# A change to a kernel

A Trainium2 kernel in raw Bass. Each change is traced through the code before it is run; then its result is given, and at the end why.

## The inputs

From the reference program:

~~~python
D_MODEL = 2048
BATCH = 1
SEQ = 256
DEPTH = 1
PLE_DIM = 256
GDN_HEADS = 8
GDN_DK = 128
GDN_DV = 128
GDN_CONV = 4
GDN_CHUNK = 64
MOBA_HEADS = 8
MOBA_DH = 128
MOBA_BLOCK = 256
MOBA_TOPK = 3
MOBA_Q_BLOCK = 64
D_FF = -(-8 * D_MODEL // (3 * 256)) * 256
RMS_EPS = 1e-6
GDN_QK_W = GDN_HEADS * GDN_DK
GDN_V_W = GDN_HEADS * GDN_DV
MOBA_W = MOBA_HEADS * MOBA_DH
MIX_W = GDN_V_W + MOBA_W
IN_SPLITS = (GDN_QK_W, GDN_QK_W, GDN_V_W, GDN_V_W, GDN_HEADS, GDN_HEADS, MOBA_W, MOBA_W, MOBA_W)
IN_W = sum(IN_SPLITS)
CONV_W = 2 * GDN_QK_W + GDN_V_W
kernel_name = "hybrid_gdn_moba_parallel_heads"
_drawn_inputs = setup_inputs
def setup_inputs(seed: int = 0) -> dict:
    key = jax.random.key(seed)
    ks = jax.random.split(key, 20)
    f32 = jnp.float32
    nrm = lambda k, shape, s: jax.random.normal(k, shape, f32) * s
    gain = lambda k, shape: 1.0 + 0.02 * jax.random.normal(k, shape, f32)
    dt = jnp.exp(jax.random.uniform(ks[6], (DEPTH, GDN_HEADS), f32, np.log(1e-3), np.log(1e-1)))
    return {
        "x": jax.random.normal(ks[0], (BATCH, SEQ, D_MODEL), f32),
        "p": jax.random.normal(ks[1], (DEPTH, BATCH, SEQ, PLE_DIM), f32),
        "attn_norm": gain(ks[2], (DEPTH, D_MODEL)),
        "w_in": nrm(ks[3], (DEPTH, D_MODEL, IN_W), D_MODEL ** -0.5),
        "conv_w": nrm(ks[4], (DEPTH, CONV_W, GDN_CONV), GDN_CONV ** -0.5),
        "A_log": jnp.log(jax.random.uniform(ks[5], (DEPTH, GDN_HEADS), f32, 1.0, 16.0)),
        "dt_bias": dt + jnp.log(-jnp.expm1(-dt)),
        "gdn_norm": gain(ks[7], (DEPTH, GDN_DV)),
        "q_norm": gain(ks[8], (DEPTH, MOBA_DH)),
        "k_norm": gain(ks[9], (DEPTH, MOBA_DH)),
        "w_o": nrm(ks[10], (DEPTH, MIX_W, D_MODEL), MIX_W ** -0.5),
        "ffn_norm": gain(ks[11], (DEPTH, D_MODEL)),
        "w_gate": nrm(ks[12], (DEPTH, D_MODEL, D_FF), D_MODEL ** -0.5),
        "w_up": nrm(ks[13], (DEPTH, D_MODEL, D_FF), D_MODEL ** -0.5),
        "w_down": nrm(ks[14], (DEPTH, D_FF, D_MODEL), D_FF ** -0.5),
        "ple_norm": gain(ks[15], (DEPTH, D_MODEL)),
        "w_ple_gate": nrm(ks[16], (DEPTH, D_MODEL, D_MODEL), D_MODEL ** -0.5),
        "w_ple_proj": nrm(ks[17], (DEPTH, PLE_DIM, D_MODEL), PLE_DIM ** -0.5),
    }
def setup_inputs(seed=0):
    import zlib
    import numpy as np
    out = dict(_drawn_inputs(seed))
    spreads = {}
    factors = {'attn_norm': 4.014,
     'gdn_norm': 7.059,
     'q_norm': 8.0,
     'k_norm': 8.0,
     'ffn_norm': 12.793,
     'ple_norm': 200.0,
     'p': 8.0,
     'w_ple_gate': 8.0,
     'w_ple_proj': 8.0}
    for name, (base, spread) in spreads.items():
        noise = np.random.default_rng([zlib.crc32(name.encode()), seed]).standard_normal(out[name].shape)
        drawn = base * np.exp(spread * noise) if base else spread * noise
        out[name] = __import__('jax').numpy.asarray(drawn.astype(out[name].dtype))
    for name, factor in factors.items():
        out[name] = (out[name] * factor).astype(out[name].dtype)
    return out
~~~

## The kernel

This version passes the check below. Parts that the changes do not touch are left out, as marked.

~~~python
from contextlib import ExitStack
import concourse.bass as bass
from concourse import mybir
ALU = mybir.AluOpType
ACT = mybir.ActivationFunctionType
AX_X = mybir.AxisListType.X
F32 = mybir.dt.float32
F32R = mybir.dt.float32r
P = 128
TOK = 256
NT = TOK // P
D = 2048
KT = D // P
CB = 512
FF = 5632
HEADS = 8
HG = 4
PLE = 256
CONV = 4
EPS = 1e-6
BANKS = 4
RING = 4
KU = 2
LEAD = 3
CHAN = 3 * HEADS
C_Z, C_BA, C_MOBA = 3 * HEADS * P, 4 * HEADS * P, 4 * HEADS * P + 2 * HEADS
LEVELS = 7
NEG = -1e30
UPB = KT // KU
U_QKV, B_QKV = 0, 0
U_Z, B_Z = U_QKV + 6 * UPB, 6
U_MIX, B_MIX = U_Z + 2 * UPB, 8
U_WO, B_WO = U_MIX + 6 * UPB, 14
FF_A, FF_B = 6, 5
U_GUA, B_GUA = U_WO + 4 * UPB, 18
U_DA, B_DA = U_GUA + FF_A * 2 * UPB, B_GUA + 2 * FF_A
U_GUB, B_GUB = U_DA + 4 * (FF_A * 4 // KU), B_DA + 4
U_DB, B_DB = U_GUB + FF_B * 2 * UPB, B_GUB + 2 * FF_B
U_PP, B_PP = U_DB + 4 * (FF_B * 4 // KU), B_DB + 4
U_PG, B_PG = U_PP + 4, B_PP + 4
UNITS = U_PG + 4 * UPB
assert not any(u % RING for u in (U_QKV, U_Z, U_MIX, U_WO, U_GUA, U_DA, U_GUB, U_DB, U_PP, U_PG))
QKV_BLOCKS = [(kind, half) for half in range(2) for kind in range(3)]
H2 = P // 2
SPLIT_STEPS = {f"{n}{l}" for n in "YZ" for l in range(1, LEVELS - 1)}
TWO_BANKS = SPLIT_STEPS | {"ct"}
LATER = {"c1": "ct", "c0": "ct", "cs": "ct", "cm": "ct", "o_s": "o", "o_n": "o", "m_sq": "mT", "m_n": "mT", "sx": "sc", "sn": "sc"}
def chunk_steps(b):
    steps = ["q_tok", "k_tok", "gcrow", "v_tok", "rest", "gramQ", "gramA", "rest"]
    for l in range(1, LEVELS - 1):
        steps += [f"Y{l}", f"Z{l}"]
    steps += [f"TT{LEVELS - 2}", f"Y{LEVELS - 1}", "ZT"]
    if b % 2:
        steps += ["ks", "u", "qs", "o", "rest", "o_s", "rest", "o_n", "rest", "ogT"]
    else:
        steps += ["u", "S", "o", "rest", "o_s", "rest", "rest", "o_n", "rest", "ogT"]
    return [(s, b) for s in steps]
def plan():
    first = [("gains", 0), ("x", 0), ("x", 1)]
    gates = {U_QKV + UPB: ("baT", 0), U_QKV + 2 * UPB + 1: ("ba", 0), U_QKV + 2 * UPB + 5: ("gc", 0)}
    at = {u: [[], []] for u in range(UNITS)}
# ... lines 62 to 65 left out
    for n in range(6):
# ... lines 67 to 71 left out
        at[u + 3][1].append(("cm", n))
    at[U_WO + 20][1].append(("p", 0))
    chains = [chunk_steps(0) + chunk_steps(2), chunk_steps(1) + chunk_steps(3)]
    done = [0, 0]
    lag = 2
    m_units = [U_MIX + (1 + j) * UPB + 2 + t for j in range(4) for t in range(NT)]
    conv_units = [U_QKV + n * UPB + j for n in range(4, 7) for j in range(4)]
    for u in range(U_QKV + 3 * UPB + 4, U_WO - 1):
        steps = []
        for c in (1, 0):
            ready = done[c] < len(chains[c]) and (c == 0 or done[0] == len(chains[0]) or done[1] + lag <= done[0])
            if ready and chains[c][done[c]][0] == "rest":
                done[c] += 1
            elif ready and u not in m_units + conv_units:
                steps.insert(0 if steps and steps[0][0] == "gramA" else len(steps), chains[c][done[c]])
                done[c] += 1
        at[u][1] += steps
    assert done == [len(c) for c in chains]
    for j in range(4):
        for t in range(NT):
            u = U_MIX + (1 + j) * UPB + 2 + t
            at[u][1].append(("m_sq", 2 * j + t))
            at[u + 3][1].append(("m_n", 2 * j + t))
            at[u + 6][0].append(("mT", 2 * j + t))
    for i, u in enumerate((U_WO - 11, U_WO - 8, U_WO - 5, U_WO - 2)):
        for k in range(2):
            at[u][k].append(("sc", 2 * i + k))
            at[u + 1][k].append(("sx", 2 * i + k))
            at[u + 2][k].append(("sn", 2 * i + k))
            at[u + 4][k].append(("pT", 2 * i + k))
            at[u + 6][k].append(("pv", 2 * i + k))
    for n in range(4):
        for g in range(2):
            late = (U_PP + 1 + g, U_PP + 3)[n - 2] if n > 1 else 0
            at[U_WO + ((16, 18, 26)[n] if n < 3 else 33 + 2 * g)][g].append(("hA", 2 * n + g))
            at[late or U_DB + FF_B * 8 // KU + 3 + 2 * n][g if n != 2 else 0].append(("hB", 2 * n + g))
    order = first[:]
    for u in range(UNITS):
        order += ([gates[u]] if u in gates else []) + at[u][0] + at[u][1]
    position = {s: n for n, s in enumerate(order)}
    last_read, uses, banks = [-1] * BANKS, [0] * BANKS, {}
    for n, (s, b) in enumerate(order):
        if s not in LATER:
            for key in [(s, b)] + ([(s + "+", b)] if s in TWO_BANKS else []):
                i = BANKS - 1 if (s, b) == ("hA", UPB - 1) else last_read.index(min(last_read))
                banks[key] = i, uses[i]
                uses[i] += 1
                last_read[i] = position[{"ct": ("cs", b), "baT": ("ct", 1)}.get(s, (s, b))]
    banks.update({(s, b): banks[LATER[s], b] for s, b in order if s in LATER})
    return first, at, banks
X_PIECES = ((0, CB // 2), (CB // 2, CB), (CB, 2 * CB), (2 * CB, 3 * CB), (3 * CB, D))
X_PIECE_OF = (0, 1, 2, 2, 3, 3, 4, 4)
LAST_PIECES = ((0, 0, CB), (1, 0, CB // 2), (1, CB // 2, CB))
MIXED = (4, 5, 7)
PLAIN = [g for g in range(UPB) if g not in MIXED]
SEQ = ([("gate", g) for g in PLAIN[:4]] + [("gate", MIXED[0]), ("up", MIXED[0])] + [("gate", g) for g in PLAIN[4:]]
       + [("gate", MIXED[1]), ("up", MIXED[1])] + [("up", PLAIN[0])]
       + [("gate", MIXED[2]), ("up", MIXED[2])] + [("up", g) for g in PLAIN[1:]])
assert len(SEQ) == 2 * UPB
FIRST_SEQ = [("gate", g) for g in PLAIN]
for n, m in enumerate(MIXED):
    FIRST_SEQ += [("gate", m), ("up", m)] + [("up", g) for g in (PLAIN[n:n + 1] if n < len(MIXED) - 1 else PLAIN[n:])]
assert len(FIRST_SEQ) == 2 * UPB
def down_order(n):
    groups = n * 4 // KU
    mixed, plain = (groups - 2, groups - 1), range(groups - 2)
    seq = [(0, g) for g in plain]
    for q, g in enumerate(mixed):
        seq += [(0, g), (1, g)] + [(1, p) for p in (plain[2:] if q else plain[:2])]
    assert len(seq) == 2 * groups
    return seq, mixed, seq.index((1, mixed[-1]))
WO_MIXED = (2, 3)
WO_SEQS = [[(0, 0), (0, 1), (0, 4), (0, 5), (0, 6), (1, 0), (0, 7), (0, 2), (1, 2), (1, 1), (1, 4), (0, 3), (1, 3),
            (1, 5), (1, 6), (1, 7)]]
assert all(sorted(seq) == [(side, g) for side in range(2) for g in range(UPB)] for seq in WO_SEQS)
WO_SEQ = [(m, side, g) for m, seq in enumerate(WO_SEQS) for side, g in seq]
WO_END = [seq.index((1, WO_MIXED[-1])) for seq in WO_SEQS]
FORMS_AT = {U_WO: 0, U_WO + 2: 1}
MIX_WO, MIX_GUA = 0, len(WO_MIXED) * len(WO_SEQS)
MIX_DA = MIX_GUA + FF_A * len(MIXED)
MIX_GUB, MIX_DB = MIX_DA + 4, MIX_DA + 4 + FF_B * len(MIXED)
MIX_PG = MIX_DB + 4
SUMS = 8
PG_MIXED = (4, 5)
PG_PLAIN = [g for g in range(UPB) if g not in PG_MIXED]
PG_SEQ = [(0, g) for g in PG_PLAIN]
for n, m in enumerate(PG_MIXED):
    PG_SEQ += [(0, m), (1, m)] + [(1, g) for g in PG_PLAIN[3 * n:3 * n + 3]]
PG_END = PG_SEQ.index((1, PG_MIXED[-1]))
assert len(PG_SEQ) == 2 * UPB
def build(nc, A):
    FIRST, AT, BANK_OF = plan()
    with ExitStack() as ctx:
        place, home = [16512], {}
        def sb(name, shape, dtype=F32, at=None):
            size = 4
            for n in shape[1:]:
                size *= n
            where = place[0] if at is None else at
            if at is None:
                place[0] += (size + 31) // 32 * 32
            home[name] = where
            return nc.alloc_sbuf_tensor_at(name, shape, dtype, offset=where)
        def sem(name):
            return ctx.enter_context(nc.semaphore(name))
        def bank(name):
            return ctx.enter_context(nc.psum_tensor(name, [P, CB], F32))
# ... lines 179 to 184 left out
        KIB = 1024
# ... lines 186 to 192 left out
        G = [{n: sb(f"{n}{c}", [P, HG, P], at=mix + (40 + 12 * c + 2 * i) * KIB) for i, n in enumerate(names)}
# ... lines 194 to 208 left out
        baT = sb("baT", [4 * HEADS, TOK], at=mix + 27 * KIB)
        row_a = sb("row_a", [KT, P], at=mix + 28 * KIB)
        tap_rows = sb("tap_rows", [CHAN, P * CONV], at=mix + 16 * KIB)
# ... lines 212 to 248 left out
        ident = sb("ident", [P, P])
        ident_r = sb("ident_r", [P, P], F32R)
# ... lines 251 to 259 left out
        NROW = 3 * KT + 3
# ... lines 261 to 269 left out
        G_ATTN, G_FFN, G_PLE, G_GDN, G_Q, G_K = 0, KT, 2 * KT, 3 * KT, 3 * KT + 1, 3 * KT + 2
        G_QS, G_OG = NROW, NROW + 1
# ... lines 272 to 275 left out
        x_ms, x_rs = (sb(n, [P, NT]) for n in ("x_ms", "x_rs"))
        x_half = [sb(f"x_half{t}", [P, 2]) for t in range(NT)]
        q_ss, q_ms, k_ss, k_ms, k_len, k_inv, k_fac, o_ss, o_ms, o_rs = (
            [sb(f"{n}{c}", [P, HG]) for c in range(2)]
            for n in ("q_ss", "q_ms", "k_ss", "k_ms", "k_len", "k_inv", "k_fac", "o_ss", "o_ms", "o_rs"))
        m_ss, m_ms, m_rs = ([sb(f"{n}{t}", [P, HG]) for t in range(NT)] for n in ("m_ss", "m_ms", "m_rs"))
        nmax, psum_p, rsum = ([sb(f"{n}{i}", [P, 2]) for i in range(4)] for n in ("nmax", "psum_p", "rsum"))
        h_ss = [sb(f"h_ss{i}", [P, NT, 4]) for i in range(2)]
        h_s, h_ms, h_rs = ([sb(f"{n}{i}", [P, NT]) for i in range(2)] for n in ("h_s", "h_ms", "h_rs"))
        def words(name, shape):
            return sb(name + "_words", shape, F32R, at=home[name])
        h_r = words("h", [P, NT, D])
        p_in_r = words("p_in", [P, NT, PLE])
        ch_r = words("ch", [P, CHAN, TOK])
        gc_r = words("gc", [P, NT, HEADS])
        tq_r, mn_r, act_r = ([words(f"{n}{t}", [P, CB]) for t in range(NT)] for n in ("tq", "mn", "act_s"))
        pr_r = [words(f"pr{i}", [P, 3 * P]) for i in range(4)]
        V_r = [words(f"V{c}", [P, HG, P]) for c in range(2)]
        t_r = [words(f"t{c}", [P, HG, H2]) for c in range(2)]
        pair = [[bank(f"pair{i}{t}") for t in range(2)] for i in range(2)]
        bg = [bank(f"bg{i}") for i in range(BANKS)]
        x1_bank = pair[1][0]
        raw_landed = [sem(f"raw_landed{i}") for i in range(RING)]
        hi_ready, lo_ready, unit_used = sem("hi_ready"), sem("lo_ready"), sem("unit_used")
        pair_free = [sem("pair_free0"), sem("pair_free1")]
        bank_full = [sem(f"bank_full{i}") for i in range(BANKS)]
        bank_free = [sem(f"bank_free{i}") for i in range(BANKS)]
        x_landed, p_landed, attn_landed = [sem(f"x_landed{n}") for n in range(len(X_PIECES))], sem("p_landed"), sem("attn_landed")
        small_landed, rows_landed, ba_landed = sem("small_landed"), sem("rows_landed"), sem("ba_landed")
        ident_ready = sem("ident_ready")
        masks_ready, consts_ready, out_landed = sem("masks_ready"), sem("consts_ready"), sem("out_landed")
        x_sq, x_rstd, ba_scaled = [sem("x_sq0"), sem("x_sq1")], sem("x_rstd"), sem("ba_scaled")
        ba_out = sem("ba_out")
# ... lines 309 to 334 left out
        t1_ready, t2_ready, t34_ready = (sem(f"t{n}_ready") for n in (1, 2, 34))
# ... lines 336 to 343 left out
        def where(step):
            i, use = BANK_OF[step]
            return bg[i], i, use
        def wait_full(eng, step):
            _, i, use = where(step)
            eng.wait_ge(bank_full[i], use + 1)
        def wait_read(eng, step):
            _, i, use = where(step)
            eng.wait_ge(bank_free[i], use + 1)
        def read_out(step, instruction):
            instruction.then_inc(bank_free[where(step)[1]], 1)
        def halves(ap):
            return ap[:, 0:HG * H2].rearrange("p (h n) -> p h n", h=HG)
        def over_heads_half(ap):
            return ap.unsqueeze(1).to_broadcast([P, HG, H2])
        def wait_full_both(eng, step, b):
            wait_full(eng, (step, b))
            wait_full(eng, (step + "+", b))
        def heads(ap):
            return ap.rearrange("p (h n) -> p h n", h=HG)
        def over_cols(ap):
            return ap.unsqueeze(2).to_broadcast([P, HG, P])
        def over_heads(ap):
            return ap.unsqueeze(1).to_broadcast([P, HG, P])
        def wait_block(eng, last_unit):
            eng.wait_ge(unit_used, last_unit + 1)
        def wait_pair_read(eng, block):
            eng.wait_ge(pair_free[block % 2], 2 * (block // 2 + 1))
# ... lines 372 to 382 left out
        def _(sp):
            def load(u, j, w, k, col):
                if not isinstance(u, int) or u >= RING:
                    sp.wait_ge(lo_ready, u - (RING - 1))
                fetch(j, w, k, col)
            def fetch(j, w, k, col):
                sp.dma_start(raw[j % RING][:], w[:, k:k + KU, bass.ds(col, CB)]).then_inc(raw_landed[j % RING], 16)
            def load_x(n):
                cs = slice(*X_PIECES[n])
                sp.dma_start(h[:, :, cs], x_d[:, :, cs]).then_inc(x_landed[n], 16)
            load_x(0)
            for j in range(6 * UPB):
# ... lines 395 to 398 left out
                if j == 3:
                    sp.dma_start(tap_rows[:], A["conv_w"][0].rearrange("(m p) j -> m (p j)", p=P)).then_inc(taps_landed, 16)
                    sp.dma_start(rows[0:KT, :], A["ffn_norm"][0].rearrange("(k p) -> k p", p=P)).then_inc(rows_landed, 16)
                    sp.dma_start(rows[KT:2 * KT, :], A["ple_norm"][0].rearrange("(k p) -> k p", p=P)).then_inc(rows_landed, 16)
                    for i, n in enumerate(("gdn_norm", "q_norm", "k_norm")):
                        sp.dma_start(rows[2 * KT + i:2 * KT + i + 1, :], A[n]).then_inc(rows_landed, 16)
                if j == 4:
                    sp.dma_start(wba_raw[:], w_in[:, :, C_BA:C_MOBA]).then_inc(ba_landed, 16)
# ... lines 407 to 428 left out
                def gate_up(i, seq):
                    for j, (side, g) in enumerate(seq):
                        w = w_gate if side == "gate" else w_up
                        if j >= RING and seq[j - RING] in [("gate", m) for m in MIXED]:
                            sp.wait_ge(t34_ready, i * len(MIXED) + (mg + MIXED.index(seq[j - RING][1]) + 1))
                            fetch(j, w, KU * g, i * CB + at * CB)
                        else:
                            load(i * (2 * UPB) + (u0 + j), j, w, KU * g, i * CB + at * CB)
# ... lines 437 to 461 left out
            for n, (t, lo, up) in enumerate(LAST_PIECES):
                sp.wait_ge(out_ready, NT * 3 + n + 1)
                sp.dma_start(out_d[:, t, 3 * CB + lo:3 * CB + up], h[:, t, 3 * CB + lo:3 * CB + up]).then_inc(out_landed, 16)
            sp.wait_ge(out_landed, 16 * (3 + len(LAST_PIECES)))
        @block.gpsimd
        def _(pool):
            g = nc.gpsimd
            n = 0
            def mask(ins):
                nonlocal n
                n += 1
                ins.then_inc(masks_ready, 1)
                pool.wait_ge(masks_ready, n)
# ... lines 475 to 478 left out
            g.affine_select(out=ident[:], in_=ident[:], compare_op=ALU.not_equal, fill=1.0, base=0,
                            pattern=[[-1, P]], channel_multiplier=1).then_inc(consts_ready, 1)
            def rstd(out, mid, ss, scale, eps, done, count):
                g.tensor_scalar(mid, ss, scale, eps, ALU.mult, ALU.add).then_inc(done, 1)
                pool.wait_ge(done, 2 * count + 1)
                g.tensor_tensor(out, mid, half[:, 0:mid.shape[1]], ALU.pow).then_inc(done, 1)
# ... lines 485 to 508 left out
            mask(g.memset(G[0]["TT"][H2:P, :, 0:H2], 0.0))
            g.memset(G[1]["TT"][H2:P, :, 0:H2], 0.0).then_inc(consts_ready, 1)
            def post(step, b):
                c, hg = b % 2, b // 2
                B = G[c]
# ... lines 514 to 533 left out
                elif step == "o_s":
                    pool.wait_ge(o_sum, 2 * (b + 1))
                    g.tensor_tensor(o_rs[c][:], o_ms[c][:], half[:, 0:HG], ALU.pow).then_inc(o_rstd, 1)
            pool.wait_ge(consts_ready, 2)
            for t in range(NT):
                pool.wait_ge(x_sq[t], 2)
# ... lines 540 to 543 left out
            pool.wait_ge(g_ready, 1)
            for u in range(U_QKV, U_WO + 1):
                for k in range(2):
                    for s in AT[u][k]:
                        post(*s)
            for i in range(2):
                pool.wait_ge(h_sum, i + 1)
                rstd(h_rs[i][:], h_ms[i][:], h_s[i][:], 1.0 / D, EPS, h_rstd, i)
        @block.tensor
        def _(pe):
            mm, tp = nc.tensor.matmul, nc.tensor.transpose
            def use(u):
                pe.wait_ge(lo_ready, u + 1)
            def k_tile(j, kk, hi, lo, banks, first, last):
                wh, wl = w_hi[j % RING][:, kk, :], w_lo[j % RING][:, kk, :]
                for t in range(NT):
                    ts = slice(t * P, t * P + P)
                    mm(banks[t][:], hi[:, ts], wh, start=first, stop=False)
                    mm(banks[t][:], hi[:, ts], wl, start=False, stop=False)
                    m = mm(banks[t][:], lo[:, ts], wh, start=False, stop=last)
                return m
            def tp_r(out, in_):
                return nc.tensor.transpose(out.bitcast(F32R), in_, ident_r[:])
            def k_tile_ba(k, bk):
                mm(bk[0:4 * HEADS, 0:TOK], wba[:, k, :], xT_hi[:, k, :], start=(k == 0), stop=False)
                return mm(bk[0:2 * HEADS, 0:TOK], wba_hi[:, k, :], xT_lo[:, k, :], start=False, stop=(k == KT - 1))
            def burst(s):
                step, b = s
                if step in LATER:
                    return
                bk, i, use_n = where(s)
                c, hg = b % 2, b // 2
                if use_n:
                    pe.wait_ge(bank_free[i], use_n)
                if step in SPLIT_STEPS:
                    bk2, i2, use_2 = where((step + "+", b))
                    if use_2:
                        pe.wait_ge(bank_free[i2], use_2)
                    joined(step, b, (halves(bk[:]), halves(bk2[:])), G[c], c, hg, (bank_full[i], bank_full[i2]))
                    return
                if step == "ct":
                    key = ("ct+", b)
# ... lines 586 to 588 left out
                    wait_pair_read(pe, B_QKV + b)
                    for o, full, m0 in ((bk, bank_full[i], 0), (bk2, bank_full[i2], 2)):
                        for m in (m0, m0 + 1):
                            for t in range(NT):
                                last = tp_r(o[:, (m - m0) * TOK + t * P:(m - m0) * TOK + t * P + P],
                                          tq_r[t][:, m * P:(m + 1) * P])
                        last.then_inc(full, 1)
                    return
                bh = heads(bk[:])
                last = None
                if step == "gains":
                    pe.wait_ge(rows_landed if b else attn_landed, 16 * 5 if b else 16)
                    if b:
                        last = tp(bk[:, 0:NROW - KT], rows[:], ident[0:NROW - KT, 0:NROW - KT])
                    else:
                        pe.wait_ge(consts_ready, 1)
                        last = tp(bk[:, 0:KT], row_a[:], ident[0:KT, 0:KT])
                elif step in ("x", "hA", "hB"):
                    if step == "x":
                        pe.wait_ge(x_landed[X_PIECE_OF[b]], 16)
                    elif b % 2 == 0:
                        block = (B_WO if step == "hA" else B_DB) + b // 2
                        wait_pair_read(pe, block)
                        if step == "hA" and b // 4 < len(WO_SEQS):
                            pe.wait_ge(wo_sum, SUMS * (b // 4) + 6)
                        if step == "hB":
                            pe.wait_ge(down_sum, SUMS * (2 if b < 4 else 3) + 6)
                    for kk in range(2):
                        for t in range(NT):
                            k = 2 * b + kk
                            o = x1_bank if (s, kk) == (("x", 0), 1) else bk
                            m = tp_r(o[:, kk * TOK + t * P:kk * TOK + t * P + P], h_r[:, t, k * P:(k + 1) * P])
                            if (s, kk, t) == (("x", 0), 1, NT - 1):
                                m.then_inc(x1_full, 1)
                            else:
                                last = m
                elif step == "p":
                    pe.wait_ge(p_landed, 16)
                    for kk in range(2):
                        for t in range(NT):
                            last = tp_r(bk[:, kk * TOK + t * P:kk * TOK + t * P + P], p_in_r[:, t, kk * P:(kk + 1) * P])
                elif step == "taps":
                    pe.wait_ge(taps_landed, 16)
                    rows_j = tap_rows[:].rearrange("m (p j) -> m j p", j=CONV)
                    for j in range(CONV):
                        last = tp(bk[:, j * CHAN:(j + 1) * CHAN], rows_j[:, j, :], ident[0:CHAN, 0:CHAN])
                elif step == "ba":
                    wait_read(pe, ("baT", 0))
                    for t in range(NT):
                        last = tp(bk[:, t * 4 * HEADS:(t + 1) * 4 * HEADS], baT[:, t * P:(t + 1) * P],
                                  ident[0:4 * HEADS, 0:4 * HEADS])
                elif step == "gc":
                    pe.wait_ge(g_ready, 1)
                    pe.wait_ge(consts_ready, 2)
                    for t in range(NT):
                        last = mm(bk[:, t * HEADS:(t + 1) * HEADS], triu[:], sc["g"][:, t, :], start=True, stop=True)
                elif step == "mT":
                    pe.wait_ge(mn_ready, b + 1)
                    for j in range(HG):
                        last = tp_r(bh[:, j, :], mn_r[c][:, j * P:(j + 1) * P])
                elif step == "sc":
                    for j in (b // HG, 2 + b // HG):
                        for t in range(NT):
                            wait_read(pe, ("mT", 2 * j + t))
                    mm(bk[:, 0:P], mT[0][:, b, 0:P], mT[1][:, b, 0:P], start=True, stop=True)
                    last = mm(bk[:, P:3 * P], mT[0][:, b, P:TOK], mT[1][:, b, :], start=True, stop=True)
                elif step == "pT":
                    pe.wait_ge(p_ready, b + 1)
                    for j in range(3):
                        last = tp_r(bk[:, j * P:(j + 1) * P], pr_r[b % 4][:, j * P:(j + 1) * P])
                elif step == "pv":
                    wait_read(pe, ("pT", b))
                    wait_pair_read(pe, B_MIX + 4 + b // HG)
                    cs = slice(b * P, b * P + P)
# ... lines 663 to 683 left out
            def delta(step, b, bh, B, c, hg):
# ... lines 685 to 725 left out
                for j in range(HG):
# ... lines 727 to 731 left out
                    elif step == "ogT":
                        last = tp_r(o, V_r[c][:, j, :])
                    elif step[0] == "Y":
                        last = mm(o[H2:P, 0:H2], B["AT"][0:H2, j, H2:P], B["t"][0:H2, j, :], start=True, stop=True)
                    elif step == "ZT":
                        last = mm(o[0:H2, 0:H2], B["y"][H2:P, j, :], B["TT"][H2:P, j, H2:P], start=True, stop=True)
                    elif step == "gcrow":
                        last = tp_r(o, gc_r[:, c, hd:hd + 1].to_broadcast([P, P]))
                    else:
                        l, r = {
                            "gramQ": lambda: (ch[:, HEADS + hd, ts], ch[:, hd, ts]),
                            "gramA": lambda: (ch[:, HEADS + hd, ts], ch[:, HEADS + hd, ts]),
                            "ks": lambda: (ch[:, HEADS + hd, ts], state[:, j, :]),
                            "qs": lambda: (ch[:, hd, ts], state[:, j, :]),
                            "u": lambda: (B["TT"][:, j, :], B["V"][:, j, :]),
                            "S": lambda: (B["KD"][:, j, :], B["T"][:, j, :]),
                            "o": lambda: (ch[:, 2 * HEADS + hd, ts], B["T"][:, j, :]),
                        }[step]()
                        last = mm(o, l, r, start=True, stop=True)
                return last
            def warm_up(count):
                for _ in range(count):
                    mm(pair[1][1][:, 0:P], ones[:], ones[:], start=True, stop=True)
            pe.wait_ge(masks_ready, 1)
            warm_up(5)
            burst(("gains", 0))
            warm_up(3)
            pe.wait_ge(ident_ready, 1)
            burst(("x", 0))
            warm_up(3)
            burst(("x", 1))
            for n in range(6):
                if n >= 2:
                    wait_pair_read(pe, B_QKV + n - 2)
                if n == 1:
                    pe.wait_ge(ba_lo, 1)
                    bk, i, use_n = where(("baT", 0))
                    pe.wait_ge(bank_free[i], use_n)
                for j in range(UPB):
                    u = U_QKV + n * UPB + j
                    if u > 1:
                        use(u)
                    for kk in range(KU):
# ... lines 775 to 779 left out
                        if u < 2:
                            pe.wait_ge(lo_ready if kk else k0_lo, u + 1)
                        last = k_tile(j, kk, xT_hi[:, k, :], xT_lo[:, k, :], pair[n % 2], k == 0, k == KT - 1)
                        if kk == KU - 1:
                            last.then_inc(unit_used, 1)
# ... lines 785 to 809 left out
            def mixed_in(k):
                if k < HEADS:
                    return og_hi[:, k, :], og_lo[:, k, :]
                return om_hi[:, k - HEADS, :], om_lo[:, k - HEADS, :]
            def product(o, hi, lo, wh, wl, first, last):
                mm(o, hi, wh, start=first, stop=False)
                mm(o, hi, wl, start=False, stop=False)
                return mm(o, lo, wh, start=False, stop=last)
            def w_o_pair(m):
                a0, a1 = slice(0, P), slice(P, TOK)
                seq, begun = WO_SEQS[m], set()
                for j, (side, g) in enumerate(seq):
# ... lines 822 to 827 left out
                    if g in WO_MIXED:
# ... lines 829 to 838 left out
                        if first and m:
                            for n in range(4):
                                wait_read(pe, ("hA", n))
                            wait_read(pe, ("p", 0))
                        if first and 1 not in begun:
# ... lines 844 to 886 left out
            def turn_act():
                for q in range(2):
                    for kk in range(2):
                        for t in range(NT):
                            cs = slice((2 * q + kk) * P, (2 * q + kk + 1) * P)
                            m = tp_r(bg[2 + q][:, kk * TOK + t * P:kk * TOK + t * P + P], act_r[t][:, cs])
                    m.then_inc(ff_full[q], 1)
# ... lines 894 to 916 left out
            def gate_up(i, u0, b0, n0, peeled, m0):
                for j, (side, g) in enumerate(FIRST_SEQ if peeled and n0 == 0 else SEQ):
                    u = i * (2 * UPB) + (u0 + j)
                    if g in MIXED:
# ... lines 921 to 923 left out
                        if q == 0:
# ... lines 925 to 927 left out
                            if peeled and n0 == 0:
                                wait_read(pe, ("hA", UPB - 2))
                        if peeled and n0 == 0 and g == UPB - 1:
                            wait_read(pe, ("hA", g))
                        mixed_units(u, j, q, i * len(MIXED) + (m0 + q + 1), None if peeled or q else i + n0)
                        continue
# ... lines 934 to 936 left out
                    if peeled and n0 == 0 and side == "gate" and g in (0, UPB - 2):
                        for n in range(6) if g == 0 else (UPB - 2,):
                            wait_read(pe, ("hA", n))
                    for kk in range(KU):
                        k = KU * g + kk
# ... lines 942 to 958 left out
            def down(ud, bd, n, n0, m0, turn_last):
                seq, dm, _ = down_order(n)
                a0, a1 = slice(0, P), slice(P, TOK)
                for m in range(2):
                    c = m + (2 if n0 else 0)
                    for j, (side, g) in enumerate(seq):
# ... lines 965 to 971 left out
                        if g in dm:
# ... lines 973 to 976 left out
                            if first:
# ... lines 978 to 983 left out
                                if m and n0:
                                    for s in range(4):
                                        wait_read(pe, ("hB", s))
                            gh, gl = w_hi[j % RING], w_lo[j % RING]
                            uh, ul = w_hi[(j + 1) % RING], w_lo[(j + 1) % RING]
# ... lines 989 to 1023 left out
                def turn_last():
                    pe.wait_ge(pair_free[1], bd)
                    pe.wait_ge(gate_sum, 2 * (n0 + n))
                    turn_act()
# ... lines 1028 to 1031 left out
            for j, (side, g) in enumerate(PG_SEQ):
                u = U_PG + j
                k0, k1 = KU * g, KU * g + 1
                if not side:
                    wait_read(pe, ("hB", g))
                if g in PG_MIXED:
                    if side:
# ... lines 1039 to 1041 left out
                    if first:
                        pe.wait_ge(pair_free[1], 2 * ((B_PG + 1) // 2))
                        for n in PG_MIXED:
                            wait_read(pe, ("hB", n))
                    gh, gl = w_hi[j % RING], w_lo[j % RING]
                    uh, ul = w_hi[(j + 1) % RING], w_lo[(j + 1) % RING]
# ... lines 1048 to 1095 left out
        def _(act):
            f = nc.scalar.activation
            act.dma_start(row_a[:], A["attn_norm"][0].rearrange("(k p) -> k p", p=P)).then_inc(attn_landed, 16)
            act.wait_ge(masks_ready, 2)
            f(warm[:], half[:, 0:1], ACT.Square)
            act.wait_ge(consts_ready, 1)
            f(ident_r[:], ident[:], ACT.Copy).then_inc(ident_ready, 1)
            def split(u, j):
                act.wait_ge(raw_landed[j % RING], (u - j % RING) * (16 // RING) + 16)
                if not isinstance(u, int) or u >= RING:
                    act.wait_ge(unit_used, u - (RING - 1))
                f(w_hi[j % RING][:], raw[j % RING][:], ACT.Copy).then_inc(hi_ready, 1)
            def post(step, b, half=None):
# ... lines 1109 to 1112 left out
                B = G[c]
# ... lines 1114 to 1119 left out
                elif step == "gains":
                    wait_full(act, s)
                    f(gains[:, KT:NROW], bk[:, 0:NROW - KT], ACT.Copy).then_inc(gain_s, 1)
                    f(gains[:, G_OG:G_OG + 1], bk[:, G_GDN - KT:G_GDN - KT + 1], ACT.Copy,
                      scale=float(P) ** 0.5).then_inc(gain_s, 1)
# ... lines 1125 to 1198 left out
                elif step == "ct":
# ... lines 1200 to 1204 left out
                    for m in range(4):
# ... lines 1206 to 1210 left out
                        f(mn[m // 2][:, cs], where(key)[0][:, cs], ACT.Copy,
                          scale=convw[:, t0 * CONV + CONV - 1:t0 * CONV + CONV]).then_inc(tap3, 1)
                elif step == "cs":
                    for q in range(2):
# ... lines 1215 to 1281 left out
            def pp_end(b):
                wait_block(act, U_PP + b)
                for t in range(NT):
                    f(pp[:, t, b * CB:(b + 1) * CB], pair[(B_PP + b) % 2][t][:], ACT.Copy).then_inc(pair_free[(B_PP + b) % 2], 1)
            def x_square(q):
                for n in ((3, 4) if q else (0, 1, 2)):
                    act.wait_ge(x_landed[n], 16)
                cs = slice(q * (D // 2), (q + 1) * (D // 2))
                f(x_junk[:, cs], h[:, 0, cs], ACT.Square, scale=float(D) ** -0.5,
                  accum_out=x_half[0][:, q:q + 1]).then_inc(x_sq[0], 1)
            def split_k(u, k):
                if not k:
                    act.wait_ge(raw_landed[u], 16)
                f(w_hi[u][:, k, :], raw[u][:, k, :], ACT.Copy).then_inc(hi_ready if k else k0_hi, 1)
# ... lines 1296 to 1302 left out
            def qkv_end(n):
                wait_block(act, U_QKV + n * UPB + UPB - 1)
                if n == 0:
                    act.wait_ge(x_rstd, 4)
                for t in range(NT):
                    f(tq[t][:], pair[n % 2][t][:], ACT.Copy, scale=x_rs[:, t:t + 1]).then_inc(pair_free[n % 2], 1)
            def z_end(b):
                wait_block(act, U_Z + (b + 1) * UPB - 1)
                if b:
                    wait_pair_read(act, B_Z + b - 1)
                else:
                    act.wait_ge(conv_done, 12)
                for t in range(NT):
                    f(sq[t][:], pair[(B_Z + b) % 2][t][:], ACT.Sigmoid, scale=x_rs[:, t:t + 1]).then_inc(z_sig, 1)
# ... lines 1317 to 1334 left out
            def mix_end(b):
                wait_block(act, U_MIX + b * UPB + UPB - 1)
                n = B_MIX + b
                for t in range(NT):
                    f(mv[:, t, (b - 4) * CB:(b - 3) * CB], pair[n % 2][t][:], ACT.Copy,
                      scale=x_rs[:, t:t + 1]).then_inc(pair_free[n % 2], 1)
            def res_end(n):
                wait_pair_read(act, B_WO + n)
                for t in range(NT):
                    f(junk[:], h[:, t, n * CB:(n + 1) * CB], ACT.Square, accum_out=h_ss[0][:, t, n:n + 1]).then_inc(h_sq, 1)
                    act.wait_ge(h_sq, 2 * n + t + 1)
            def split_mixed(u, j, n, wo_first, between=None):
                act.wait_ge(t1_ready, n)
                act.wait_ge(unit_used, u - (RING - 1))
                f(w_hi[j % RING][:], raw[j % RING][:], ACT.Copy).then_inc(hi_ready, 1)
                if between:
                    between()
                if not wo_first:
                    act.wait_ge(t_used, n - 1)
                act.wait_ge(t34_ready, n)
                f(t_hi[:, 0, :], t_raw[:, 0, :], ACT.Copy).then_inc(t_hi_ready, 1)
                f(t_hi[:, 1:3, :], t_raw[:, 1:3, :], ACT.Copy).then_inc(t_hi_ready, 1)
            def w_o_forms(q):
                act.wait_ge(wo_form, 4 * (q + 1))
                f(W_hi[:, q, :, :], F_raw[:], ACT.Copy).then_inc(wo_rounded, 1)
            def w_o_first(m):
                act.wait_ge(t_used, MIX_WO + len(WO_MIXED) * (m + 1))
                if m:
                    act.wait_ge(wo_sum, SUMS * m)
                f(v_s[:], bg[0][:], ACT.Copy).then_inc(wo_p1, 1)
# ... lines 1365 to 1388 left out
            def turned(n, kt):
                for q in range(2):
                    act.wait_ge(ff_full[q], n + 1)
                    act.wait_ge(h_rstd, 2)
                    f(actT_hi[:, bass.ds(kt + 2 * q, 2), :], bg[2 + q][:].rearrange("p (k n) -> p k n", k=2),
                      ACT.Copy).then_inc(act_hi_ready, 1)
# ... lines 1395 to 1408 left out
            def res_squares(n):
                wait_pair_read(act, B_DB + n)
                for t in range(NT):
                    f(junk[:], h[:, t, n * CB:(n + 1) * CB], ACT.Square, accum_out=h_ss[1][:, t, n:n + 1]).then_inc(h_sq, 1)
                    act.wait_ge(h_sq, 8 + 2 * n + t + 1)
# ... lines 1414 to 1470 left out
            for u in range(U_PP, UNITS):
# ... lines 1472 to 1485 left out
                if u == U_PG + PG_END:
# ... lines 1487 to 1489 left out
                    for t in range(NT):
                        act.wait_ge(gate_sum, 2 * (FF_A + FF_B) + t + 1)
                        f(gate_s[t][:], gate_s[t][:], ACT.Sigmoid, scale=h_rs[1][:, t:t + 1]).then_inc(pair_free[0], 1)
                if u == U_PG + 2 * UPB - 1:
# ... lines 1494 to 1509 left out
        def _(dve):
            v = nc.vector
            def split(u, j):
                dve.wait_ge(hi_ready, u + 1)
                v.tensor_tensor(w_lo[j % RING][:], raw[j % RING][:], w_hi[j % RING][:].bitcast(F32),
                                ALU.subtract).then_inc(lo_ready, 1)
            hi_base = {"x": 0, "hA": KT, "hB": 2 * KT}
            def flip(out, tile):
                return v.transpose(out[:].rearrange("p h n -> p (h n)"), tile[:].rearrange("p h n -> p (h n)"))
            def post(step, b, half=None):
# ... lines 1520 to 1523 left out
                B = G[c]
# ... lines 1525 to 1583 left out
                elif step == "ba":
# ... lines 1585 to 1587 left out
                    dve.wait_ge(ba_scaled, 1)
                    dve.wait_ge(consts_ready, 2)
                    dve.wait_ge(small_landed, 32)
                    read_out(s, v.tensor_tensor(sc["dt_in"][:], ba_s[:, :, HEADS:2 * HEADS],
# ... lines 1592 to 1739 left out
                elif step == "sc":
                    wait_full(dve, s)
                    if b >= 4:
                        wait_full(dve, ("pT", b - 4))
                    read_out(s, v.tensor_tensor(pr[b % 4][:], bk[:, 0:3 * P], causal[:], ALU.add))
                    wait_read(dve, s)
# ... lines 1746 to 1758 left out
            def x_square(q):
                for n in ((3, 4) if q else (0, 1, 2)):
                    dve.wait_ge(x_landed[n], 16)
                cs = slice(q * (D // 2), (q + 1) * (D // 2))
                v.tensor_tensor_reduce(x_junk2[:, cs], h[:, 1, cs], h[:, 1, cs], 1.0 / D, 0.0, ALU.mult, ALU.add,
                                       x_half[1][:, q:q + 1]).then_inc(x_sq[1], 1)
            def split_k(u, k):
                dve.wait_ge(hi_ready if k else k0_hi, u + 1)
                v.tensor_tensor(w_lo[u][:, k, :], raw[u][:, k, :], w_hi[u][:, k, :].bitcast(F32),
                                ALU.subtract).then_inc(lo_ready if k else k0_lo, 1)
# ... lines 1769 to 1774 left out
            def z_end(b):
                for t in range(NT):
                    dve.wait_ge(z_sig, 2 * b + t + 1)
                    v.scalar_tensor_tensor(out=zg[:, t, b * CB:(b + 1) * CB], in0=pair[(B_Z + b) % 2][t][:],
                                           scalar=x_rs[:, t:t + 1], in1=sq[t][:], op0=ALU.mult,
                                           op1=ALU.mult).then_inc(pair_free[(B_Z + b) % 2], 1)
# ... lines 1781 to 1795 left out
            def res_end(last_unit, n):
                wait_block(dve, last_unit)
                for t in range(NT):
                    o = h[:, t, n * CB:(n + 1) * CB]
                    v.tensor_tensor(o, o, pair[(B_WO + n) % 2][t][:], ALU.add).then_inc(pair_free[(B_WO + n) % 2], 1)
            def split_mixed(u, j, n, first, between):
                jg, ju = (j - 1) % RING, j % RING
                if first:
                    wait_read(dve, ("hA", UPB - 2))
                dve.wait_ge(lo_ready, u)
                dve.wait_ge(raw_landed[ju], (u - ju) * (16 // RING) + 16)
# ... lines 1807 to 1835 left out
            def w_o_rests(q):
                dve.wait_ge(wo_rounded, q + 1)
                v.tensor_tensor(W_lo[:, q, :, :], F_raw[:], W_hi[:, q, :, :].bitcast(F32), ALU.subtract).then_inc(wo_rest, 1)
            def add(o, a, b, done, sums=None, count=None, op=ALU.add):
                if count:
                    dve.wait_ge(sums, count)
                v.tensor_tensor(o, a, b, op).then_inc(done, 1)
# ... lines 1843 to 1885 left out
            def turned(n, kt):
                for q in range(2):
                    dve.wait_ge(act_hi_ready, n * 2 + (q + 1))
                    ks = bass.ds(kt + 2 * q, 2)
                    v.tensor_tensor(actT_lo[:, ks, :], bg[2 + q][:].rearrange("p (k n) -> p k n", k=2),
                                    actT_hi[:, ks, :].bitcast(F32), ALU.subtract).then_inc(ff_free[q], 1)
# ... lines 1892 to 1973 left out
            for n, n0, ug, ud, bgt, mg, md in ((FF_A, 0, U_GUA, U_DA, B_GUA, MIX_GUA, MIX_DA),
# ... lines 1975 to 1978 left out
                down(ud, n, n0, md)
            def finish(b, gate, done, count):
                pieces = LAST_PIECES if b == 3 else ((0, 0, CB), (1, 0, CB))
                for i, (t, lo, up) in enumerate(pieces):
                    cs = slice(b * CB + lo, b * CB + up)
                    dve.wait_ge(done, count + i + 1)
                    v.tensor_tensor(gate[t][:, lo:up], gate[t][:, lo:up], pp[:, t, cs], ALU.mult).then_inc(pg_mul, 1)
                    dve.wait_ge(pg_mul, 2 * b + i + 1)
                    v.tensor_tensor(h[:, t, cs], h[:, t, cs], gate[t][:, lo:up], ALU.add).then_inc(out_ready, 1)
            for u in range(U_PP, UNITS):
                side, g = PG_SEQ[u + LEAD - U_PG] if 0 <= u + LEAD - U_PG < 2 * UPB else (0, 0)
# ... lines 1990 to 2022 left out
_INS = ["x", "p", "attn_norm", "w_in", "conv_w", "A_log", "dt_bias", "gdn_norm", "q_norm", "k_norm",
        "w_o", "ffn_norm", "w_gate", "w_up", "w_down", "ple_norm", "w_ple_gate", "w_ple_proj"]
def kernel(**inputs):
# ... lines 2026 to 2031 left out
    for name in _INS:
        a = _np.ascontiguousarray(inputs[name])
        arrays[f"in_{name}_dram"] = a
        args[name] = nc.dram_tensor(f"in_{name}_dram", a.shape, _mybir.dt.from_np(a.dtype), kind="ExternalInput").ap()
    args["out"] = nc.dram_tensor("out_0_dram", (1, TOK, D), _mybir.dt.float32, kind="ExternalOutput").ap()
# ... lines 2037 to 2040 left out
~~~

## The check

Each version is built for the chip and then run in the instruction-level simulator with its race detector on. The run must end, and the outputs must be finite and agree with the reference within bounds. A version can fail by a data race, a semaphore race, a deadlock, NaN or inf, wrong values, a read of memory that it has not written, or a refusal by the build. The simulator fills memory that was never written with NaN and refuses most reads of bytes that still belong to an earlier tile.

## Change 1, to the kernel above

~~~diff
--- before.py
+++ after.py
@@ -130,7 +130,7 @@
 assert len(SEQ) == 2 * UPB
 FIRST_SEQ = [("gate", g) for g in PLAIN]
 for n, m in enumerate(MIXED):
-    FIRST_SEQ += [("gate", m), ("up", m)] + [("up", g) for g in (PLAIN[n:n + 1] if n < len(MIXED) - 1 else PLAIN[n:])]
+    FIRST_SEQ += [("gate", m), ("up", m)] + [("up", g) for g in (PLAIN[0:2], PLAIN[2:3], PLAIN[3:])[n]]
 assert len(FIRST_SEQ) == 2 * UPB
 def down_order(n):
     groups = n * 4 // KU
~~~

### Trace

1. The diff has one hunk. The tail of each round in `FIRST_SEQ` changes from PLAIN[n:n+1] or PLAIN[n:] to PLAIN[0:2], PLAIN[2:3], PLAIN[3:]. This moves units among ring slots `j % RING` of `raw`, `w_hi` and `w_lo`, and moves the waits on `lo_ready` and `t34_ready`. No shape or allocation changes.

2. Sequence contents. UPB = 8, MIXED = (4,5,7), PLAIN = [0,1,2,3,6].
 Before: j0-4 gate 0,1,2,3,6; j5 gate4, j6 up4, j7 up0; j8 gate5, j9 up5, j10 up1; j11 gate7, j12 up7; j13-15 up 2,3,6.
 After: j0-4 the same; j5 gate4, j6 up4, j7 up0, j8 up1; j9 gate5, j10 up5; j11 up2; j12 gate7, j13 up7; j14 up3, j15 up6.
 There are 16 entries, each group once per side, so the assert holds. Each up still directly follows its mixed gate.

3. Are the operands on PE present in time? hA6 and hA7 are turned at U_WO+33 and U_WO+35, which are U_GUA+1 and U_GUA+3. Group 7 is now multiplied at j12 instead of j11, and PE still has `wait_read(pe, ("hA", g))` for g == UPB - 1. The plain gates stay at j0-4 with their waits. Each first gate product still precedes the up of the same group. This closes.

4. Do the mixed counts keep their order? `t34_ready` is awaited at `mg + MIXED.index(...) + 1`. MIXED is still met as 4, 5, 7, giving counts 1, 2, 3. Those numbers stay right wherever they are awaited.

5. Ring reuse on SP, first mixed pair. gate4 sits at j5 in slot 1. The fetch for j9 has seq[5] = gate4, so `sp.wait_ge(t34_ready, ... + 1)` precedes it. Could this be a cycle? Forms 1 need units 5 and 6 landed; both were fetched before j9. There is no cycle. up4 in slot 2 is refilled by j10, behind the same wait in SP's program order.

6. Middle pair. gate5 at j9 is in slot 1; its refill is j13, with seq[9] = gate5, so SP waits for form count 2. Units 9 and 10 are fetched earlier. up5 in slot 2 is refilled by j14, behind that wait. This is ordered.

7. Last pair. gate7 is at j12, slot 0. Its refill would be j16, which is not in this sequence: it is j = 0 of the next `gate_up` call, also slot 0. The guard reads `if j >= RING and seq[j - RING] in [...]`, so j = 0 takes the `else` branch: `load(...)` with `sp.wait_ge(lo_ready, u - (RING - 1))`. Let U be the first unit of the peeled block. The next block starts at U+16, so the wait is lo_ready >= U+13, met once the rest of unit U+12 (gate7) is written.

8. Is raw gate7 dead at that value? In DVE's `split_mixed` for up7, u = U+13, with `jg, ju = (j - 1) % RING, j % RING`, so jg = 0. It begins with `dve.wait_ge(lo_ready, u)`, the very value U+13 that releases SP, and then waits for raw_landed of slot ju. The forms are made after that. Its form lines are left out, but SP's printed special case withholds a mixed gate's slot until `t34_ready`, and ACT makes `t_hi` only after `act.wait_ge(t34_ready, n)`. The gate's raw slot therefore stays in use until count 3, later than lo_ready = U+13.

9. Does another SP wait cover it? j13 waits for forms 2. j14 and j15 wait for lo_ready U+11 and U+12. j16 waits for U+13. None reaches forms 3 of gate7. The lines between gate_up calls on SP are partly left out; the printed helper holds no such wait. Previously gate7 was at j11, refilled by j15 in the same call under forms 3, and up7 in slot 0 followed that wait. In `SEQ` gate7 is at j10, refilled by j14, also inside the call. The new placement at j12 is the first mixed gate among the last four entries.

10. Consequence. The DMA into raw[0] for the next block's gate 0 can run while DVE still reads raw[0] as gate7 for its forms. The Trainium skill describes engines as independent, synchronised by semaphores alone, so nothing orders write after read. Late forms would also mix wrong weights into the product.

11. Other places: `w_hi` and `w_lo` reuse goes through `unit_used`, which follows u and not the group. SBUF space is unchanged. No hang was found in the printed waits.

12. Weighing: the unguarded refill of slot 0 is met at the first gate_up boundary. The race detector would report it before any comparison of values, so a data race is forecast. The remaining doubt is the unprinted form lines.

Verdict before the run: it fails with a data race (chance of passing: 7 in 100).

### Result

The version failed with a data race.

~~~text
RaceCondition: Single-core race (core 0)
READ(raw0_51) without proper synchronization with prior op WRITE(raw0_51) that updates raw_landed0 to 656, but this READ only waited on raw_landed0 >= 640. The prior op is SDMA packets on HWDGE queue of SP (qSPDynamicHW) engines 0,1,2,3,4,5,6,7,8,9,10,11,12,13,14,15 (#175 on engine 0).
Prior Instruction I-627 :  SP DMACopy out=[dt.float32@raw0_51_set:[[1024, 128], [512, 2], [1, 512]], R64[SP_bcreg0_lo:SP_bcreg0_hi]] in=[dt.float32@in_w_gate_dram_set:R[SP_tmp_625][[5632, 128], [720896, 2], [1, 512]], R64[SP_bcreg0_lo:SP_bcreg0_hi]] queue=qSPDynamicHW mode=Copy oob_is_err=True cce_op=AluOpType.bypass single_packet=False ant_dge_precooked=True  update:S[raw_landed0]+=16
Current Instruction I-10517 : DVE TensorTensor wait:S[raw_landed1]>=640 out=[dt.float32@raw1_52_set:[[1024, 128], [1, 512]]] in=[dt.float32@raw1_52_set:[[1024, 128], [1, 512]], dt.float32@raw0_51_set:[[1024, 128], [1, 512]]] op=AluOpType.add  update:S[t1_ready]++1
~~~

## Trying a fix

Steps 7 to 9 found it. `raw_landed1` 640 is unit 157, up7 at U_GUA+13, whose `t1_ready` sum reads gate7 in `raw0` (640, unit 156). The write raising `raw_landed0` to 656 is unit 160. Before each block's first fetch, SP must await all earlier forms.

~~~diff
--- before.py
+++ after.py
@@ -428,4 +428,5 @@
             for u0, u1, n, at, mg, md in ((U_GUA, U_DA, FF_A, 0, MIX_GUA, MIX_DA), (U_GUB, U_DB, FF_B, FF_A, MIX_GUB, MIX_DB)):
                 def gate_up(i, seq):
+                    sp.wait_ge(t34_ready, i * len(MIXED) + mg)
                     for j, (side, g) in enumerate(seq):
                         w = w_gate if side == "gate" else w_up
~~~

Forms of block i count from `i * len(MIXED) + mg + 1`, so the new wait covers every earlier pair, gate7 at j12 included. Those forms need units up to U+13, all fetched before the wait, so no cycle appears in the printed lines. The same wait is harmless at the other blocks. The remaining risk is a left-out line on ACT or DVE that fixes the position of the last pair. Chance of passing: 80 in 100.

The patched version passed the check.

The pass confirms that waiting for the earlier forms before unit 160 closes the reported race; the patched version was not run on a chip. It cures the fault and keeps the change's order, giving up only that refill's early start. The cause's "Before each block's first fetch, SP must await" asks too much: a block in `SEQ` has gate7 at j10, so j14's fetch already waited for its forms. The printed sequences show no other place to mend.

## Why change 1 failed

The deciding rule comes from the code: a mixed gate's raw slot is held until `t34_ready`, since its forms are made from `raw` after `lo_ready` has already passed. Before the change, gate7 stood at j11, so j15 refilled its slot under that wait in the same call, and SP's program order put every later load behind it. Wrong values are possible on a chip too, since the Trainium skill's page "Trainium Architecture — The Big Picture" says engines synchronise only through semaphores; no run on a chip shows them.

The trace in hindsight. Steps 7 to 9 decided it. Step 8 inferred the form's read of `raw[0]` from `jg` and SP's special case, because the form lines are left out; the message's add with `raw0` as operand settles that. Step 9 leaned on SP lines partly left out between the calls; the reported race shows that no wait there covers the read, and the patched version passes once one is added. The wrong products of step 10 were not run.

To carry over. When a unit order is changed over a ring whose refill guard looks back only inside the current sequence (`j >= RING`), check each specially guarded unit against the last RING entries: its refill belongs to the next call and gets only the ordinary wait.
